# A change to a kernel

A Trainium2 kernel in raw Bass. Each change is traced through the code before it is run; then its result is given, and at the end why.

## The inputs

From the reference program:

~~~python
D_MODEL = 2048
BATCH = 1
SEQ = 256
DEPTH = 1
DN_HEADS = 8
DN_DK = 128
DN_DV = 128
CONV_W = 4
RET_HEADS = 8
RET_DK = 64
RET_DV = 128
CHUNK = 64
ROPE_BASE = 10000.0
N_KEYS = 128
N_EXPERTS = N_KEYS * N_KEYS
PK_HEADS = 8
PK_DQ = 256
PK_TOPK = 16
TOK_BLOCK = 128
PLE_DIM = 256
EPS = 1e-6
DN_QK = DN_HEADS * DN_DK
DN_V = DN_HEADS * DN_DV
CONV_CH = 2 * DN_QK + DN_V
RET_QK = RET_HEADS * RET_DK
RET_V = RET_HEADS * RET_DV
D_MIX = DN_V + RET_V
SPLIT_SIZES = (CONV_CH, DN_V, DN_HEADS, DN_HEADS, RET_QK, RET_QK, RET_V, RET_V)
IN_COLS = CONV_CH + DN_V + 2 * DN_HEADS + 2 * RET_QK + 2 * RET_V
kernel_name = "hybrid_deltanet_retention_peer_block"
_drawn_inputs = setup_inputs
def setup_inputs(seed: int = 0) -> dict:
    key = jax.random.key(seed)
    ks = jax.random.split(key, 24)
    f32 = jnp.float32
    def nrm(k, shape, scale):
        return jax.random.normal(k, shape, f32) * scale
    def gain(k, shape):
        return 1.0 + 0.02 * jax.random.normal(k, shape, f32)
    L = DEPTH
    x = nrm(ks[0], (BATCH, SEQ, D_MODEL), 1.0)
    p = nrm(ks[1], (L, BATCH, SEQ, PLE_DIM), 1.0)
    positions = (jax.random.randint(ks[2], (BATCH, 1), 0, 1024, dtype=jnp.int32)
                 + jnp.arange(SEQ, dtype=jnp.int32)[None, :])
    norm_mix = gain(ks[3], (L, D_MODEL))
    w_in = nrm(ks[4], (L, D_MODEL, IN_COLS), D_MODEL ** -0.5)
    conv_w = nrm(ks[5], (L, CONV_CH, CONV_W), CONV_W ** -0.5)
    a_log = jnp.log(jax.random.uniform(ks[6], (L, DN_HEADS), f32, 1.0, 16.0))
    dt = jnp.exp(jax.random.uniform(ks[7], (L, DN_HEADS), f32, math.log(1e-3), math.log(1e-1)))
    dt_bias = dt + jnp.log(-jnp.expm1(-dt))
    dn_norm = gain(ks[8], (L, DN_DV))
    ret_gn_w = gain(ks[9], (L, RET_V))
    ret_gn_b = nrm(ks[10], (L, RET_V), 0.02)
    w_out = nrm(ks[11], (L, D_MIX, D_MODEL), D_MIX ** -0.5)
    norm_ffn = gain(ks[12], (L, D_MODEL))
    w_pq = nrm(ks[13], (L, D_MODEL, PK_HEADS * PK_DQ), D_MODEL ** -0.5)
    sub_keys = nrm(ks[14], (L, PK_HEADS, 2, N_KEYS, PK_DQ // 2), (PK_DQ // 2) ** -0.5)
    expert_u = nrm(ks[15], (L, N_EXPERTS, D_MODEL), D_MODEL ** -0.5)
    expert_v = nrm(ks[16], (L, N_EXPERTS, D_MODEL), PK_HEADS ** -0.5)
    norm_ple = gain(ks[17], (L, D_MODEL))
    w_ple_gate = nrm(ks[18], (L, D_MODEL, D_MODEL), D_MODEL ** -0.5)
    w_ple_proj = nrm(ks[19], (L, PLE_DIM, D_MODEL), PLE_DIM ** -0.5)
    norm_final = gain(ks[20], (D_MODEL,))
    return {"x": x, "p": p, "positions": positions, "norm_mix": norm_mix, "w_in": w_in,
            "conv_w": conv_w, "a_log": a_log, "dt_bias": dt_bias, "dn_norm": dn_norm,
            "ret_gn_w": ret_gn_w, "ret_gn_b": ret_gn_b, "w_out": w_out, "norm_ffn": norm_ffn,
            "w_pq": w_pq, "sub_keys": sub_keys, "expert_u": expert_u, "expert_v": expert_v,
            "norm_ple": norm_ple, "w_ple_gate": w_ple_gate, "w_ple_proj": w_ple_proj,
            "norm_final": norm_final}
def setup_inputs(seed=0):
    import zlib
    import numpy as np
    out = dict(_drawn_inputs(seed))
    spreads = {}
    factors = {'dn_norm': 11.183,
     'ret_gn_w': 11.174,
     'ret_gn_b': 11.436,
     'norm_ffn': 7.489,
     'norm_ple': 64.0,
     'norm_final': 8.27}
    for name, (base, spread) in spreads.items():
        noise = np.random.default_rng([zlib.crc32(name.encode()), seed]).standard_normal(out[name].shape)
        drawn = base * np.exp(spread * noise) if base else spread * noise
        out[name] = __import__('jax').numpy.asarray(drawn.astype(out[name].dtype))
    for name, factor in factors.items():
        out[name] = (out[name] * factor).astype(out[name].dtype)
    return out
~~~

## The kernel

This version passes the check below. Parts that the changes do not touch are left out, as marked.

~~~python
from contextlib import ExitStack
import numpy as np
import concourse.bass as bass
from concourse import mybir
F32 = mybir.dt.float32
F32R = mybir.dt.float32r
BF16 = mybir.dt.bfloat16
I32 = mybir.dt.int32
U32 = mybir.dt.uint32
ALU = mybir.AluOpType
ACT = mybir.ActivationFunctionType
AX_X = mybir.AxisListType.X
ds = bass.ds
P = 128
# ... lines 15 to 51 left out
RAW = 4
# ... lines 53 to 70 left out
CHUNKS = N_KEYS
T_V = T_U + 2 * CHUNKS
T_PLE = T_V + 2 * CHUNKS
# ... lines 74 to 79 left out
C_IDENT, C_IOTA, C_INVF = 0, 128, 256
# ... lines 81 to 110 left out
def build(nc, x, w_in_cols, w_in_rows, w_ab, w_out, w_pq, expert_u, u_table, v_table, w_gate, w_ple, p_t,
          positions, norm_ffn, keep_c, mix_c, norm_cols, conv_cols, sub_keys_t, ab_cols, dn_norm, ret_gn_w,
          ret_gn_b, norm_final, out, h_spill, gate_map, few_picks, few_scales):
    with ExitStack() as ctx:
        def sb(name, shape, dt=F32):
            return ctx.enter_context(nc.sbuf_tensor(name, shape, dt))
        def sem(name):
            return ctx.enter_context(nc.semaphore(name))
# ... lines 119 to 137 left out
        ps = ctx.enter_context(nc.psum_tensor("ps", [P, 8, 512], F32))
        ident = keep[:, C_IDENT:C_IDENT + P]
# ... lines 140 to 190 left out
        def round_tile(act, n, slot, use, turn, first=False):
# ... lines 192 to 196 left out
        def rest_tile(dve, n, slot, use, first=False):
# ... lines 198 to 206 left out
        def pair_tile(pe, n, use, k, out_ap, turn=None, tokens=SEQ):
# ... lines 208 to 222 left out
        def both_halves(bank):
            return ps[:, bank, :].rearrange("p (h t) -> p t h", h=2)
        def row_tile(pe, n, use, k, outs, last=7, turn=None, first_d=0):
# ... lines 226 to 269 left out
        def gate_banks(parity):
            return ps[:, 6 - 2 * parity:8 - 2 * parity, :]
        def half_range(half):
            return range(DC) if half is None else range(8 * half, 8 * half + 8)
        def turned_rows(d, half):
            bank = d // 2 if half is None else 4 + d // 2 if half == 0 else d // 2 - 4
            return ps[:, bank, (d % 2) * SEQ:(d % 2 + 1) * SEQ]
        def pe_turn_half(pe, rows_ap, half):
            for b in range(4):
                for k in range(4):
                    d, tb = 8 * half + 2 * b + k // 2, k % 2
                    mm = pe.transpose(ps[:, 4 - 4 * half + b, k * P:(k + 1) * P], rows_ap[:, tb, d * P:(d + 1) * P], ident)
                mm.then_inc(turned, 1)
        def pe_turn(pe, rows_ap):
            for b in range(8):
                for k in range(4):
                    d, tb = 2 * b + k // 2, k % 2
                    mm = pe.transpose(ps[:, b, k * P:(k + 1) * P], rows_ap[:, tb, d * P:(d + 1) * P], ident)
# ... lines 288 to 308 left out
        ret_scores, ret_masked, ret_out = sem("ret_scores"), sem("ret_masked"), sem("ret_out")
# ... lines 310 to 325 left out
        o_done, o_copied, o_mean, o_root = sem("o_done"), sem("o_copied"), sem("o_mean"), sem("o_root")
# ... lines 327 to 407 left out
        psg = ps[:].rearrange("p b (j n) -> p b j n", j=4)
        ps2 = ps[:].rearrange("p (b c) n -> p b (c n)", c=2)
        spread = ps[:, 4:8, :].rearrange("p b (c t) -> p (b c) t", c=2)
# ... lines 411 to 441 left out
        def take_ple(dve, g):
            dve.wait_ge(lo_used, T_PLE + g + 1)
            dve.tensor_copy(ple[:, :, 512 * g:512 * (g + 1)],
                            ps[:, 2 - 2 * (g % 2):4 - 2 * (g % 2), :]).then_inc(taken, 1)
# ... lines 446 to 451 left out
        def _(sp):
# ... lines 453 to 459 left out
            def stream(base, source, start, stop):
                with sp.Fori(start, stop) as i:
                    for k in range(RAW):
                        n, slot, _, _ = tile_at(base, i, RAW, k)
# ... lines 464 to 477 left out
            def value_block(j, half=0, moved=0):
                for k in range(RAW):
                    n, slot, _, _ = tile_at(T_V + CHUNKS * half, j, RAW, k)
# ... lines 481 to 503 left out
        def _(act):
# ... lines 505 to 565 left out
            with act.Fori(0, 8) as p:
                for k in range(4):
# ... lines 568 to 571 left out
                    if k == 2:
                        act.wait_ge(qk_summed, p + 1)
                        act.activation(roots, ps[:, 5, :], ACT.Sqrt, bias=eps_c).then_inc(qk_root, 1)
# ... lines 575 to 665 left out
            def copy_scores(q):
                for tb in range(TB):
                    act.wait_ge(scores_done, TB * q + tb + 1)
                    act.activation(scores_quad[:, q, :, tb], ps[:, score_bank(q, tb), :].rearrange("p (j n) -> p j n", j=2),
# ... lines 670 to 807 left out
        def _(dve):
# ... lines 809 to 812 left out
            for tb in range(TB):
# ... lines 814 to 819 left out
                dve.tensor_scalar(diag[:, tb], ident, stat[:, 14 + tb:15 + tb], None, ALU.mult).then_inc(diag_ready, 1)
# ... lines 821 to 861 left out
            def take_rows(g, parity):
                dve.wait_ge(lo_used, T_ROW + 8 * g + 8)
                dve.tensor_scalar(rows[:, ds(g, 1)].rearrange("p a b c -> p (a b) c"),
                                  ps[:, 2 - 2 * parity:4 - 2 * parity, :], 1.0, None, ALU.mult).then_inc(taken, 1)
# ... lines 866 to 875 left out
            def gates_first():
                dve.tensor_copy(selector, ident[0:8, 0:8].unsqueeze(2).broadcast_to([8, 8, P])).then_inc(selector_ready, 1)
                dve.tensor_copy(tmp8[0:64, :], ps[0:64, 4, 0:SEQ]).then_inc(ab_copied, 1)
# ... lines 879 to 923 left out
            dve.tensor_copy(gcol, ps[:, 3, 0:80].rearrange("p (b c) -> p b c", b=2)).then_inc(decay_cols_ready, 1)
# ... lines 925 to 939 left out
            def mask_scores(h):
                dve.wait_ge(ret_scores, h + 1)
                dve.tensor_tensor(att_first[:, h], ps[:, 4 + h % 4, 0:P], ret_decay[:, h, 0:P], ALU.mult)
                dve.tensor_tensor(att_second[h // 4][:, h % 4], ps[:, 4 + h % 4, P:3 * P], ret_decay[:, h, P:3 * P],
                                  ALU.mult).then_inc(ret_masked, 1)
# ... lines 945 to 960 left out
            eye = ident.unsqueeze(1).broadcast_to([P, 4, P])
# ... lines 962 to 1055 left out
            for g in range(2):
                dve.wait_ge(o_done, g + 1)
                dve.tensor_copy(o_rows(g), psg[:, 6 + g]).then_inc(o_copied, 1)
# ... lines 1059 to 1104 left out
            def take_out(g, parity):
                dve.wait_ge(lo_used, T_OUT + 8 * g + 8)
                dve.tensor_tensor(xh[:, :, ds(512 * g, 512)], ps[:, 2 - 2 * parity:4 - 2 * parity, :],
# ... lines 1108 to 1118 left out
            for tb in range(TB):
                dve.tensor_tensor(xh[:, tb, 1536:D], ps[:, tb, :], xn[:, tb, 1536:D], ALU.add).then_inc(last_added, 1)
# ... lines 1121 to 1146 left out
            def choose(unit, tile):
# ... lines 1148 to 1166 left out
                    for n, _ in enumerate(sixteen([key_in[:, k] for k in range(2)], [key_work[:, k] for k in range(2)],
# ... lines 1168 to 1176 left out
                    for n, _ in enumerate(sixteen([cand_row], [cand_work], [best], [best_index])):
# ... lines 1178 to 1320 left out
            def take_half(half):
                dve.wait_ge(lo_used, T_V + CHUNKS * (half + 1))
                for b in range(8):
                    dve.tensor_reduce(v_cols[half][:, b], ps[:, b, 0:2 * MANY].rearrange("p (h t) -> p t h", h=2), AX_X,
# ... lines 1325 to 1344 left out
            def add_experts(half):
                for tb in range(TB):
                    dve.wait_ge(rows_done, TB * half + tb + 1)
                    dst = xh[:, tb, half * 1024:(half + 1) * 1024].rearrange("p (b n) -> p b n", b=2)
                    dve.tensor_tensor(dst, ps[:, 4 * half + 2 * tb:4 * half + 2 * tb + 2, :], dst,
                                      ALU.add).then_inc(taken, 1)
            dve.memset(selector_few[:, 0:FEW_FROM], 0.0)
            dve.tensor_reduce(selector_few[:, FEW_FROM:P], ident.rearrange("p (g s) -> p s g", g=FEW_GROUPS), AX_X,
# ... lines 1353 to 1403 left out
        def _(pool):
# ... lines 1405 to 1453 left out
            for n in range(2 * FEW_STEPS):
                r, table = n % FEW_STEPS, u_table if n < FEW_STEPS else v_table
                for q in range(2):
                    slot, _ = few_slot(n, q)
# ... lines 1458 to 1464 left out
                    pool.indirect_dma_start(few_slots[slot], None, table.rearrange("e (h f) -> (e h) f", h=2),
                                            bass.IndirectOffsetOnAxis(ap=few_index[:, q, r:r + 1], axis=0)
                                            ).then_inc(few_landed[slot], 16)
            pool.wait_ge(final_landed, 16)
            for g in range(3):
                pool.wait_ge(taken, TAKEN_PLE + g + 1)
                c = slice(512 * g, 512 * (g + 1))
                pool.tensor_tensor(final[:, :, c], xh[:, :, c], final_w[:, c].unsqueeze(1).broadcast_to([P, TB, 512]),
                                   ALU.mult).then_inc(weighted, 1)
        @block.tensor
        def _(pe):
            for tb in range(TB):
                pe.wait_ge(x_landed[tb], 16)
                pe.wait_ge(diag_ready, tb + 1)
                for b in range(8):
                    for k in range(tb, 4, 2):
                        d = 2 * b + k // 2
                        mm = pe.matmul(ps[:, b, k * P:(k + 1) * P], xh[:, tb, d * P:(d + 1) * P], diag[:, tb],
                                       start=True, stop=True)
                    if tb == 1:
                        mm.then_inc(turned, 1)
            def pair_chunk(base, i, c, turn=None, bank=0, between=None, tokens=SEQ):
                for k in range(2):
                    n, _, use, _ = tile_at(base, i, 4, 2 * c + k)
                    pair_tile(pe, n, use, k, ps[:, bank + c, :], turn=turn, tokens=tokens)
                    if between and k == 0:
                        between()
            pair_chunk(0, 0, 0, turn=0)
            pair_chunk(0, 0, 1)
            def ab_products(half):
                pe.wait_ge(ab_hi_ready, half + 1)
                pe.wait_ge(ab_lo_ready, half + 1)
                for d8 in range(8):
                    d, o = 8 * half + d8, ps[0:64, 4, 0:SEQ]
                    pe.matmul(o, ab_part(0)[:, d8], act_hi[:, d, :], start=(d == 0), stop=False)
                    pe.matmul(o, ab_part(0)[:, d8], act_lo[:, d, :], start=False, stop=False)
                    mm = pe.matmul(o, ab_part(1)[:, d8], act_hi[:, d, :], start=False, stop=(d == DC - 1))
                mm.then_inc(ab_used, 1)
            for start, stop in ((1, AB_ROUND), (AB_ROUND, IN_CHUNKS // 2)):
                with pe.Fori(start, stop) as i:
                    for c in range(2):
                        pe.wait_ge(taken, 2 * i + c - 1)
                        pair_chunk(0, i, c)
                if start == 1:
                    ab_products(0)
            ab_products(1)
            def row_groups(base, count, taken_before, turn=None, between=None, bank=0):
                def row_round(i, turn):
                    for g in range(2):
                        pe.wait_ge(taken, taken_before - 1 + 2 * i + g)
                        for k in range(8):
                            n, _, use, _ = tile_at(base, i, 16, 8 * g + k)
                            row_tile(pe, n, use, k, [ps[:, bank + 2 - 2 * g + tb, :] for tb in range(TB)],
                                     turn=turn if g == 0 else None)
                            if between:
                                between(i, 8 * g + k)
                row_round(0, turn)
                with pe.Fori(1, count // 2) as i:
                    row_round(i, None)
            def sum_squares(i, k):
                if not (isinstance(i, int) and i == 0) and k % 4 == 1:
                    p = 4 * i - 4 + k // 4
                    pe.wait_ge(qk_squared, p + 1)
                    pe.matmul(ps[:, 5, :], ones_m, squares, start=True, stop=True).then_inc(qk_summed, 1)
            row_groups(T_ROW, ROW_GROUPS, IN_CHUNKS, between=sum_squares)
            pe.wait_ge(decay_row, 1)
            pe.wait_ge(taken, IN_CHUNKS + ROW_GROUPS - 1)
            for b in range(TB):
                mm = pe.transpose(ps[:, 3, 40 * b:40 * b + 40], gb[0:40, b * P:(b + 1) * P], ident[0:40, 0:40])
            mm.then_inc(decay_col, 1)
            pe.wait_ge(selector_ready, 1)
            pe.wait_ge(ab_copied, 1)
            pe.wait_ge(qk_root, 8)
            for h in range(DN_HEADS):
                mm = pe.matmul(spread[:, h, :], selector[:, h, :], gb[0:8, :], start=True, stop=True)
            mm.then_inc(decay_spread, 1)
            pe.wait_ge(taken, IN_CHUNKS + ROW_GROUPS)
            pe.wait_ge(qk_normed, 8)
            pe.wait_ge(decay_cols_ready, 1)
            for g in HEAD_ORDER:
# ... lines 1545 to 1550 stand in the diff
                if h == 0:
                    pe.wait_ge(expo_ready, 4)
# ... lines 1553 to 1558 stand in the diff
                    for x12 in range(2):
                        mm = pe.matmul(ps[:, 4 + h % 4, at:at + c1 - c0], rot[rowsl, 2 + x12, g, m * P:(m + 1) * P],
                                       rot[rowsl, x12, g, c0:c1], start=(x12 == 0), stop=(x12 == 1))
                mm.then_inc(ret_scores, 1)
            def turn_kv(b):
                for g in range(2):
                    for kv in range(2):
                        for j in range(4):
                            mm = pe.transpose(psg[:, 2 * g + kv, j], channel(1 + kv, 2 * b + g, j), ident)
# ... lines 1568 to 1573 stand in the diff
                    o = ps[:, 4 + 2 * tb + h // 4, (h % 4) * P:(h % 4 + 1) * P]
                    for m in range(tb + 1):
                        weights = att_second[h // 4][:, h % 4, m * P:(m + 1) * P] if tb else att_first[:, h]
                        mm = pe.matmul(o, weights,
                                       rows[:, 2 + h // 4, m, (h % 4) * P:(h % 4 + 1) * P],
                                       start=(m == 0), stop=(m == tb))
                mm.then_inc(ret_out, 1)
            pe.wait_ge(k_rows, 2)
            pe.wait_ge(v_rows, 2)
            turn_kv(1)
            pe.wait_ge(ret_copied, 2)
            for g in range(4):
                for j in range(4):
                    mm = pe.matmul(psg[:, 4 + g, j], channel(1, g, j), channel(0, g, j), start=True, stop=True)
                mm.then_inc(att_done, 1)
            pe.wait_ge(k_rows, 4)
            pe.wait_ge(v_rows, 4)
            for level in range(1, LEVELS):
                def inner_products(g, level=level):
                    if level == 1:
                        pe.wait_ge(inv_updated, g + 1)
                    pe.wait_ge(blocks_ready, 4 * level + g + 1)
                    for j in range(4):
                        mm = pe.matmul(psg[:, g, j], blocks[:, g, j], inv_t[:, g, j], start=True, stop=True)
                    mm.then_inc(inner_done, 1)
                def outer_products(g, level=level):
                    if level == 1:
                        pe.wait_ge(att_used, 4)
                    pe.wait_ge(inner_copied, 4 * level + g - 3)
                    pe.wait_ge(inv_updated, 4 * level + g - 3)
                    for j in range(4):
                        if level < LEVELS - 1:
                            mm = pe.matmul(change(g)[:, j], inner[:, g, j], half_of(inv[:, g, j], level, 0), start=True, stop=True)
                    for j in range(4):
                        if level > SQUARE_LEVELS:
                            mm = pe.matmul(change_t(g)[:, j], inv[:, g, j], half_of(inner[:, g, j], level, 1),
                                           start=True, stop=True)
                    mm.then_inc(outer_done, 1)
                inner_products(0)
                inner_products(1)
                outer_products(0)
                inner_products(2)
                outer_products(1)
# ... lines 1617 to 1622 stand in the diff
                    mm = pe.matmul(psg[:, g, j], inv_t[:, g, j], v_row[0][:, g, j], start=True, stop=True)
                mm.then_inc(new_done, 1)
            pe.wait_ge(kd_ready, 1)
            for g in range(2):
                pe.wait_ge(new_copied, g + 1)
                for j in range(4):
                    mm = pe.matmul(psg[:, 4 + g, j], k_dec[:, g, j], v_new[:, g, j], start=True, stop=True)
                mm.then_inc(state_done, 1)
            for g in range(2):
                for j in range(4):
                    mm = pe.matmul(psg[:, 6 + g, j], att[:, g, j], v_new[:, g, j], start=True, stop=True)
                mm.then_inc(o_done, 1)
            for g in range(2):
                pe.wait_ge(state_copied, g + 1)
                for j in range(4):
                    mm = pe.matmul(psg[:, g, j], channel(1, 2 + g, j), state[:, g, j], start=True, stop=True)
                mm.then_inc(from_state, 1)
            for g in range(2):
                for j in range(4):
                    mm = pe.matmul(psg[:, 2 + g, j], channel(0, 2 + g, j), state[:, g, j], start=True, stop=True)
                mm.then_inc(q_state, 1)
            for g in range(2):
                pe.wait_ge(rhs_ready, g + 1)
                for j in range(4):
                    mm = pe.matmul(psg[:, 4 + g, j], inv_t[:, 2 + g, j], rhs[:, 2 + g, j], start=True, stop=True)
                mm.then_inc(new_done, 1)
            for g in range(2):
                pe.wait_ge(new_copied, g + 3)
# ... lines 1651 to 1656 stand in the diff
            pe.wait_ge(last_added, TB)
            for tb in range(TB):
                for b in range(8):
                    if b % 2 == 0:
                        pe.wait_ge(query_scaled, 4 * tb + b // 2 + 1)
                    for k in range(tb, 4, 2):
                        d = 2 * b + k // 2
                        mm = pe.transpose(ps[:, b, k * P:(k + 1) * P], xn[:, tb, d * P:(d + 1) * P], ident)
                    if tb == 1:
                        mm.then_inc(turned, 1)
            pair_chunk(T_PQ, 0, 0, turn=2)
            pair_chunk(T_PQ, 0, 1)
            def score_keys(q):
                pe.wait_ge(taken, TAKEN_OUT + 4 * q + 4)
                if q >= 2:
                    pe.wait_ge(scores_ready, TB * (q - 1))
                for tb in range(TB):
                    for k in range(4):
                        hp = 4 * q + k
                        mm = pe.matmul(ps[:, score_bank(q, tb), k * P:(k + 1) * P], query_t[:, hp, tb * P:(tb + 1) * P],
                                       keys_t[:, hp, :], start=True, stop=True)
                    mm.then_inc(scores_done, 1)
            pe.wait_ge(keys_landed, 16)
            for i in range(1, PQ_CHUNKS // 2):
                for c in range(2):
                    pe.wait_ge(taken, TAKEN_OUT - 1 + 2 * i + c)
                    pair_chunk(T_PQ, i, c)
                    if c == 0 and i >= 2 and i % 2 == 0:
                        score_keys(i // 2 - 1)
            def expert_round(i):
                for c in range(2):
                    if not (isinstance(i, int) and i == 0):
                        pe.wait_ge(pre_ready, 2 * i + c - 1)
                    pair_chunk(T_U, i, c, bank=U_BANK, tokens=MANY,
                               between=(lambda: score_keys(3)) if isinstance(i, int) and c == 0 else None)
            expert_round(0)
            with pe.Fori(1, CHUNKS // 2) as i:
                expert_round(i)
            def value_round(half, i, first=False):
                for c in range(4):
                    v, use = CHUNKS * half + 4 * i + c, c % SPLIT
                    pe.wait_ge(hi_ready, T_V + v + 1)
                    pe.wait_ge(stage_lo_ready, v + 1)
                    for b in range(8):
                        if first and c == 0 and half == 1:
                            pe.wait_ge(v_taken, b + 1)
                        if first and c == 0 and half == 0 and b >= U_BANK:
                            pe.wait_ge(pre_ready, CHUNKS - 1 + b - U_BANK)
                        mm = pe.matmul(ps[:, b, 0:2 * MANY], hi[:, use, b * P:(b + 1) * P], stages[c],
                                       start=(first and c == 0), stop=False, skip_group_check=True)
                    mm.then_inc(hi_used, 1)
                    pe.wait_ge(lo_ready, T_V + v + 1)
                    for b in range(8):
                        mm = pe.matmul(ps[:, b, 0:MANY], lo[:, use, b * P:(b + 1) * P], stages[c][:, 0:MANY],
                                       start=False, stop=False, skip_group_check=True)
                    mm.then_inc(lo_used, 1)
            def expert_rows(half):
                if half == 1:
                    pe.wait_ge(v_taken, 16)
                for tb in range(TB):
                    if tb == 1:
                        pe.wait_ge(selector_few_ready, 1)
                        pe.wait_ge(few_done, 4 * FEW_STEPS)
                        for q in range(2):
                            if half == 0:
                                pe.wait_ge(v_taken, 8 + 2 + q + 1)
                            c = slice(TILE * half + 512 * q, TILE * half + 512 * (q + 1))
                            pe.matmul(ps[:, 4 * half + 2 + q, :], selector_few, few_sum[:, c], start=True, stop=False,
                                      skip_group_check=True)
                    n = P if tb == 0 else FEW_FROM
                    for b in range(8):
                        if half == 0 and b % 4 == 0:
                            pe.wait_ge(v_taken, 8 + 2 * tb + b // 4 + 1)
                        mm = pe.matmul(ps[0:n, 4 * half + 2 * tb + b // 4, (b % 4) * P:(b % 4 + 1) * P],
                                       v_cols[half][:, b, tb * P:tb * P + n], ident, start=(tb == 0), stop=True,
                                       skip_group_check=True)
                    mm.then_inc(rows_done, 1)
            def ple_tile(g):
                n, _, use, _ = tile_at(T_PLE, 0, 4, g)
                pe.wait_ge(taken, TAKEN_H0 if g < 2 else TAKEN_H + g - 1)
                row_tile(pe, n, use, 0, [ps[:, 2 - 2 * (g % 2) + tb, :] for tb in range(TB)], last=0, first_d=8)
# ... lines 1738 to 1752 left out
            row_groups(T_GATE, D // 512, TAKEN_PLE, turn=3, bank=4)
# ... lines 1754 to 1815 left out
~~~

## The check

Each version is built for the chip and then run in the instruction-level simulator with its race detector on. The run must end, and the outputs must be finite and agree with the reference within bounds. A version can fail by a data race, a semaphore race, a deadlock, NaN or inf, wrong values, a read of memory that it has not written, or a refusal by the build. The simulator fills memory that was never written with NaN and refuses most reads of bytes that still belong to an earlier tile.

## Change 1, to the kernel above

~~~diff
--- before.py
+++ after.py
@@ -1545,6 +1545,9 @@
                 for j in range(4):
                     mm = pe.matmul(psg[:, g, j], channel(1, g, j), channel(1, g, j), start=True, stop=True)
                 mm.then_inc(kk_done, 1)
+            def keep_busy(bank, count):
+                for _ in range(count):
+                    pe.transpose(ps[:, bank, 3 * P:4 * P], ident, ident)
             pe.wait_ge(q_rotated, 2)
             pe.wait_ge(k_rotated, 2)
             for h in range(RET_HEADS):
@@ -1553,6 +1556,7 @@
                 if h == 2:
                     pe.wait_ge(expo_ready, 8)
                 if h >= 4:
+                    keep_busy(4, 8)
                     pe.wait_ge(ret_masked, h - 3)
                 g, rowsl = h // 4, slice(HALF * (h % 4), HALF * (h % 4 + 1))
                 for m, (c0, c1), at in ((0, (0, SEQ), 0), (1, (P, SEQ), SEQ)):
@@ -1568,6 +1572,7 @@
                         mm.then_inc(kv_turned, 1)
             pe.wait_ge(blocks_ready, 4)
             turn_kv(0)
+            keep_busy(4, 16)
             pe.wait_ge(ret_masked, 8)
             for tb in range(TB):
                 for h in range(RET_HEADS):
@@ -1617,6 +1622,7 @@
                 inner_products(3)
                 outer_products(2)
                 outer_products(3)
+            keep_busy(2, 18)
             pe.wait_ge(inv_updated, 4 * LEVELS)
             for g in range(2):
                 for j in range(4):
@@ -1651,6 +1657,8 @@
                 for j in range(4):
                     mm = pe.matmul(psg[:, g, j], att[:, 2 + g, j], v_new[:, 2 + g, j], start=True, stop=True)
                 mm.then_inc(o_done, 1)
+            pe.wait_ge(o_copied, 2)
+            keep_busy(7, 60)
             meet(pe)
             pe_turn(pe, mixed)
             row_groups(T_OUT, D // 512, IN_CHUNKS + ROW_GROUPS, turn=1)
~~~

### Trace

1. The hunks in order.
 - Hunk 1 defines `keep_busy(bank, count)`: `count` transposes of `ident` into `ps[:, bank, 3 * P:4 * P]`, columns 384 to 511, with no increment.
 - Hunk 2 calls `keep_busy(4, 8)` for h = 4 to 7, ahead of `pe.wait_ge(ret_masked, h - 3)`.
 - Hunk 3 calls `keep_busy(4, 16)` after `turn_kv(0)`, ahead of `pe.wait_ge(ret_masked, 8)`.
 - Hunk 4 calls `keep_busy(2, 18)` ahead of the `inv_updated` wait.
 - Hunk 5 adds `pe.wait_ge(o_copied, 2)` and `keep_busy(7, 60)` ahead of `meet(pe)`.

2. Is the new operand form legal? `ident` is `keep[:, C_IDENT:C_IDENT + P]`, 128 by 128, and the same transpose with `ident` as its third argument stands in `pe_turn`. The output is 128 fp32 columns, 512 bytes, inside one 2 KiB bank. TensorE writes PSUM here, so the form holds.

3. Hunk 2, the bytes. Score matmuls write `ps[:, 4 + h % 4, at:at + c1 - c0]`: columns 0 to 255, then 256 to 383. The fillers use columns 384 to 511. No score byte is overwritten. Each accumulation pair has ended before a filler is issued, so cleared written-bits cost nothing either.

4. Does the vector engine still read bank 4 when the fillers run? `mask_scores(h)` waits `ret_scores >= h + 1`, then reads `ps[:, 4 + h % 4, 0:P]` and `P:3 * P`, and the second read increments `ret_masked`.
 - h = 0: scores go to bank 4, `ret_scores` = 1. The masking of head 0 may start.
 - h = 1, 2, 3: scores go to banks 5, 6, 7. The only waits are `expo_ready` 4 and 8, the latter at h = 2. The printed lines do not show what those values stand for beyond their names, and neither is a wait on `ret_masked`.
 - h = 4: eight transposes write bank 4 on all four quadrants. Only afterwards comes `ret_masked >= 1`, the acknowledgement that head 0's bank 4 reads are over.
 The wait that guarded bank 4 now stands behind the new writes.

5. Could `expo_ready >= 8` at h = 2 imply that head 0 has been masked? The increments of `expo_ready` are in left-out lines, so that trip alone is not settled. Trip h = 5 is independent of it. At h = 4 the scores of head 4 go to bank 4 and `ret_scores` becomes 5, which releases `mask_scores(4)`. At h = 5 the fillers write bank 4 with nothing in between. The acknowledgement of head 4 is `ret_masked` = 5, and the wait at h = 5 asks for 2, after the fillers. At h = 6 and h = 7 the values asked for are 3 and 4, still below 5. So the loop itself never orders `mask_scores(4)` against the fillers of h = 5, 6 and 7.

6. Do disjoint columns excuse this? By the Trainium skill's PSUM page, two engines on the same bank and 32-partition quadrant at once raise a collision, different columns included, and a colliding reader mostly gets wrong data. Both accesses cover all 128 partitions. The pair is a bank conflict.

7. Hunk 3. After h = 7 the last value waited for is 4. `blocks_ready >= 4` precedes `turn_kv(0)`; whether it stands behind `mask_scores(4)` on the vector queue is in left-out lines. It remains open and does not affect step 5.

8. Hunk 4. Does bank 2 have a reader? `inner_products(2)` fills `psg[:, 2]`. `outer_products(2)` waits `inner_copied >= 4 * level - 1`, which by name covers group 2 of that level. `outer_products` waits `att_used` 4 at level 1, which suggests that `change` lives in banks 4 to 7; its definition is left out. No printed line reads bank 2 at that point.

9. Hunk 5. Bank 7 holds `psg[:, 6 + 1]`, read by `dve.tensor_copy(o_rows(g), psg[:, 6 + g]).then_inc(o_copied, 1)`. Value 2 is reached after the g = 1 copy, so the added wait covers exactly that read. Its source is `o_done` 1 and 2, incremented by PE well before, so the wait can be met. The later second-half outputs shown go to banks 0 to 5. `pe_turn` rewrites bank 7 afterwards on the same engine, in issue order.

10. Weighing. Hunks 4 and 5 show no fault in printed lines. Hunk 2 writes bank 4 while `mask_scores(4)`, and perhaps `mask_scores(0)`, may be reading it, with the guarding wait placed later. No byte is lost through overlap and no semaphore changes its counts, so the forecast is a report of unordered access to one PSUM bank.

Verdict before the run: it fails with a data race (chance of passing: 10 in 100).

### Result

The version failed with a data race.

~~~text
PsumBankConflict: PSUM bank conflict (core 0): DVE READ(ps) and the earlier PE WRITE(ps) both use PSUM bank 4, partitions 0-31, and nothing orders them: the earlier instruction is PE instruction #1738 and engine DVE is only synchronized with PE instructions through #1718.
Prior Instruction I-10714 :  PE Matmult out=[dt.float32@ps_set+2432:[[4096, 128], [1, 128]]] in=[dt.float32@keep_set:[[259, 128], [1, 128]], dt.float32@keep_set:[[259, 128], [1, 128]]] start_tensor_calc=True stop_tensor_calc=True is_transpose=True tile_size=(128, 128) tile_position=(0, 0) 
Current Instruction I-3910 : DVE TensorTensor wait:S[ret_scores]>=1 out=[dt.float32@arena_set+29696:[[32768, 128], [1, 128]]] in=[dt.float32@ps_set+2048:[[4096, 128], [1, 128]], dt.float32@arena_set+25600:[[32768, 128], [1, 128]]] op=AluOpType.mult 
~~~

## Trying a fix

Step 4 found it: `ps_set+2432` is bank 4, column 384 (2048 + 384), PE #1738; `mask_scores(0)` reads `ps_set+2048`, synchronized only through #1718. Fillers need the bank's acknowledgement first: `h - 3` in the loop, 5 for hunk 3, likely `4 * LEVELS - 1` if `change_t` uses bank 2.

~~~diff
--- before.py
+++ after.py
@@ -1557,6 +1557,6 @@
                     pe.wait_ge(expo_ready, 8)
                 if h >= 4:
-                    keep_busy(4, 8)
                     pe.wait_ge(ret_masked, h - 3)
+                    keep_busy(4 + h % 4, 8)
                 g, rowsl = h // 4, slice(HALF * (h % 4), HALF * (h % 4 + 1))
                 for m, (c0, c1), at in ((0, (0, SEQ), 0), (1, (P, SEQ), SEQ)):
@@ -1573,4 +1573,5 @@
             pe.wait_ge(blocks_ready, 4)
             turn_kv(0)
+            pe.wait_ge(ret_masked, 5)
             keep_busy(4, 16)
             pe.wait_ge(ret_masked, 8)
@@ -1623,4 +1624,5 @@
                 outer_products(2)
                 outer_products(3)
+            pe.wait_ge(inv_updated, 4 * LEVELS - 1)
             keep_busy(2, 18)
             pe.wait_ge(inv_updated, 4 * LEVELS)
~~~

Each loop filler now writes bank `4 + h % 4` after head h - 4 was masked, before head h's scores replace it on the same queue. Value 5 covers head 4's reads of bank 4. Both added waits ask for less than the wait that already follows, so neither adds a deadlock. Remaining risk lies in left-out readers: the placement of `change_t` and a reader of bank 7 other than `o_rows`. Chance of passing: 88 in 100.

The patched version passed the check.

The run confirms the repaired order in the simulator; the patched version was not run on a chip. The patch cures the fault. It gives up hunk 2's overlap: loop fillers no longer run during the `ret_masked` wait. Hunk 3's fillers wait for 5 first. That 5 stands for head 4 assumes that `mask_scores` is called in head order, and its calls are in left-out lines. The wait for `4 * LEVELS - 1` rests on a guess about left-out lines. No printed line needs it, and no run tested hunks 4 and 5 alone.

## Why change 1 failed

The rule is the one on the Trainium skill's PSUM page: bank and quadrant are the unit, not the columns. Before the change, `pe.wait_ge(ret_masked, h - 3)` stood ahead of every score write that reused a bank, and so held PE behind the masking of head h - 4. On a chip the harm would come whenever the two accesses overlap (not run).

The trace in hindsight. The forecast was right. Step 4 decided it, and step 6 supplied the bank rule.

Step 4 has one false detail. For h = 1, 2, 3 it says "The only waits are `expo_ready` 4 and 8"; the wait for 4 stands at h = 0, so those trips hold only the wait for 8.

The failing run settles step 5's open question: `expo_ready` >= 8 does not order `mask_scores(0)` before the fillers. The step's own pair, `mask_scores(4)` against the fillers of h = 5, follows from the printed counts 5 and 2, but the message names head 0.

Step 7 rested on left-out lines and stays open; the patched version guards that place with `ret_masked` 5. Step 8 leaned on names whose definitions are left out, and the patched version adds a wait there, so its pass does not show whether hunk 4 was safe as written.

To carry over. When new writes to PSUM are placed, check that something ahead of them, here a wait, orders them behind every earlier access by another engine to the same bank and quadrant, since unused columns do not separate two engines.
